# A change to a kernel

A Trainium2 kernel in raw Bass. Each change is traced through the code before it is run; then its result is given, and at the end why.

## The inputs

From the reference program:

~~~python
D_MODEL = 1024
BATCH = 1
SEQ = 256
DEPTH = 2
ROPE_THETA = 10000.0
MLA_HEADS = 8
MLA_NOPE_DIM = 64
MLA_ROPE_DIM = 32
MLA_V_DIM = 64
MLA_Q_RANK = 768
MLA_KV_RANK = 256
Q_BLOCK = 128
NSA_HEADS = 8
NSA_GROUPS = 2
NSA_HEADS_PER_GROUP = NSA_HEADS // NSA_GROUPS
NSA_HEAD_DIM = 64
CMP_BLOCK = 32
CMP_STRIDE = 16
CMP_HIDDEN = 2 * NSA_HEAD_DIM
SEL_BLOCK = 64
SEL_TOPN = 16
WINDOW = 512
NSA_Q_CHUNK = 64
FORCE_SCORE = 1e9
PEER_HEADS = 8
PEER_KEY_DIM = 128
PEER_N_KEYS = 128
PEER_N_EXPERTS = PEER_N_KEYS * PEER_N_KEYS
PEER_TOPK = 16
PEER_TOKEN_CHUNK = 128
DEEPNORM_ALPHA = (2 * DEPTH) ** 0.25
DEEPNORM_BETA = (8 * DEPTH) ** -0.25
LN_EPS = 1e-5
RMS_EPS = 1e-6
NEG_BIG = -1e30
MLA_MIX = MLA_HEADS * MLA_V_DIM
NSA_MIX = NSA_HEADS * NSA_HEAD_DIM
IN_WIDTHS = (MLA_Q_RANK, MLA_KV_RANK, MLA_ROPE_DIM, NSA_MIX,
             6 * NSA_GROUPS * NSA_HEAD_DIM, 3 * NSA_HEADS, 2 * D_MODEL)
IN_WIDTH = sum(IN_WIDTHS)
kernel_name = "hybrid_mla_nsa_peer_deepnorm"
~~~

The reference program's inputs, by name, type and shape:

~~~text
x: float32 [1, 256, 1024]
positions: int32 [1, 256]
ln_in_g: float32 [1024]
ln_in_b: float32 [1024]
w_in: float32 [2, 1024, 4408]
mla_q_norm: float32 [2, 768]
mla_w_uq: float32 [2, 768, 768]
mla_kv_norm: float32 [2, 256]
mla_w_ukv: float32 [2, 256, 1024]
nsa_cmp_k_pe: float32 [2, 32, 64]
nsa_cmp_k_w1: float32 [2, 2048, 128]
nsa_cmp_k_w2: float32 [2, 128, 64]
nsa_cmp_v_pe: float32 [2, 32, 64]
nsa_cmp_v_w1: float32 [2, 2048, 128]
nsa_cmp_v_w2: float32 [2, 128, 64]
w_branch_mla: float32 [2, 512, 1024]
w_branch_nsa: float32 [2, 512, 1024]
w_out: float32 [2, 1024, 1024]
ln1_g: float32 [2, 1024]
ln1_b: float32 [2, 1024]
peer_w_query: float32 [2, 1024, 1024]
peer_sub_keys: float32 [2, 8, 2, 128, 64]
peer_u: float32 [2, 16384, 1024]
peer_v: float32 [2, 16384, 1024]
ln2_g: float32 [2, 1024]
ln2_b: float32 [2, 1024]
~~~

## The kernel

This version passes the check below. Parts that the changes do not touch are left out, as marked.

~~~python
from contextlib import ExitStack
import numpy as np
import concourse.bass as bass
from concourse import mybir
F32 = mybir.dt.float32
F32R = mybir.dt.float32r
I32 = mybir.dt.int32
U32 = mybir.dt.uint32
BF16 = mybir.dt.bfloat16
ALU = mybir.AluOpType
ACT = mybir.ActivationFunctionType
AX = mybir.AxisListType
P = 128
SEQ, D, DEPTH = 256, 1024, 2
TT = SEQ // P
DK = D // P
HEADS = 8
NOPE, ROPE, VDIM = 64, 32, 64
QKD = NOPE + ROPE
Q_RANK, KV_RANK = 768, 256
HD = 64
GROUPS = 2
CMP_BLOCK, CMP_STRIDE = 32, 16
NCMP = (SEQ - CMP_BLOCK) // CMP_STRIDE + 1
NKEYS, TOPK = 128, 16
ALPHA = (2 * DEPTH) ** 0.25
LN_EPS, RMS_EPS, NEG = 1e-5, 1e-6, -1e30
MLA_SCALE, NSA_SCALE = QKD ** -0.5, HD ** -0.5
# ... lines 29 to 39 left out
GW = GROUPS * HD
COLS_A = [(C_NQ, 512), (C_KV, GW), (C_KV + 2 * GW, GW), (C_KV + 4 * GW, GW), (C_KV + 5 * GW, GW)]
ROT = HEADS + 3 * GROUPS
# ... lines 43 to 62 left out
TURNS = NT // SLOTS
AHEAD = 3
assert NT % SLOTS == 0 and FRONT % SLOTS == 0
A_LAT, A_RMS, A_B, A_HID, A_KCVC, A_CS, A_ATT, A_BR, A_PQ, A_SCR, A_U, A_G = (
# ... lines 67 to 70 left out
NACC = 256
R_RMS, R_HID, R_KCVC, R_CS, R_O, R_SCR, R_G = 0, 2, 3, 4, 6, 14, 22
NREADY = R_G + SEQ // 4
# ... lines 74 to 81 stand in the diff
OPEN = 1
UNITS = [("mla", 0), ("mla", 1), ("sel", 0), ("win", 0), ("sel", 1), ("win", 1)]
NU = len(UNITS) * TT
O_OF = [0, 1, 2, 2, 3, 3]
def unit(u):
    tt, i = divmod(u, len(UNITS))
# ... lines 88 to 93 stand in the diff
        self.apart = apart
    def link(self, ins):
        ins.then_inc(self.sem, 1)
        self.n += 1
        self.eng.wait_ge(self.sem, self.base + self.n)
        if self.apart is not None:
            self.eng.sem_inc(self.apart, 1)
# ... lines 101 to 103 left out
    def settle(self):
        self.eng.wait_ge(self.sem, self.base + self.n)
        if self.apart is not None:
            self.eng.sem_inc(self.apart, 1)
    def end(self):
        assert self.n == self.per_pass, (self.n, self.per_pass)
def build(nc, t, out):
    with ExitStack() as ctx:
        def sem(name):
            return ctx.enter_context(nc.semaphore(name))
        base = 16512
        def at(name, shape, dt, offset):
            return nc.alloc_sbuf_tensor_at(name, shape, dt, offset=base + offset)
        K = 1024
# ... lines 118 to 127 left out
        qT = at("qT", [P, HEADS, SEQ], F32, 32 * K)
        kT = at("kT", [P, HEADS, SEQ], F32, 40 * K)
        ln_par = at("ln_par", [P, 2, D], F32, 40 * K)
        rot = at("rot", [P, TT, ROT, HD], F32, 48 * K)
        mix = at("mix", [P, 2, 2, 512], F32, 48 * K)
        v_win = at("v_win", [P, TT, GW], F32, 55 * K)
        v_sel = at("v_sel", [P, TT, GW], F32, 56 * K)
# ... lines 135 to 147 stand in the diff
        scr = at("scr", [P, 16, 2 * NKEYS], F32, 112 * K)
        o = 128 * K
        xs = at("xs", [P, TT, D], F32, o)
        xT_hi = at("xT_hi", [P, DK, SEQ], F32R, o + 8 * K)
        xT_lo = at("xT_lo", [P, DK, SEQ], F32R, o + 16 * K)
# ... lines 153 to 161 left out
        def small(name, shape, dt=F32):
            size = int(np.prod(shape[1:])) * (2 if dt == BF16 else 4)
            got = at(name, shape, dt, where[0])
            where[0] += (size + 31) // 32 * 32
            assert base + where[0] <= 229344
            return got
# ... lines 168 to 170 left out
        ident_r = small("ident_r", [P, P], F32R)
        causal_r = small("causal_r", [P, P], F32R)
        cmask = small("cmask", [P, TT, NCMP])
# ... lines 174 to 205 left out
        negmax = small("negmax", [P, 2, 4])
        sums = small("sums", [P, 2, 4])
        recip = small("recip", [P, 2, 4])
        cs = small("cs", [P, TT, HEADS, 16])
        cst = small("cst", [P, TT, 3, HEADS])
        lat_g = small("lat_g", [P, 8])
# ... lines 212 to 218 stand in the diff
        freq = small("freq", [P, 48])
        ang = at("ang", [P, 4, TT, 48], F32, 0)
        warm = small("warm", [P, 2])
        acc = ctx.enter_context(nc.psum_tensor("acc", [P, 2, 512], F32))
        tr = ctx.enter_context(nc.psum_tensor("tr", [P, 2, 512], F32))
        wide = ctx.enter_context(nc.psum_tensor("wide", [P, TT, 1024], F32))
# ... lines 225 to 228 left out
        acc_ready = sem("acc_ready")
        acc_read = [sem("acc_read0"), sem("acc_read1")]
        tr_ready = sem("tr_ready")
        tr_read = [sem("tr_read0"), sem("tr_read1")]
# ... lines 233 to 274 left out
        whole_ready = sem("whole_ready")
# ... lines 276 to 284 left out
        apart = sem("apart")
        block = ctx.enter_context(nc.Block())
        @block.sync
        def _(sp):
# ... lines 289 to 294 left out
            def load(l, src, first, turns):
                with sp.Fori(0, turns) as q:
                    for s in range(SLOTS):
                        turn = l * TURNS + (q + first // SLOTS)
# ... lines 299 to 363 left out
        def _(act):
# ... lines 365 to 371 left out
            def tr_copy(l, i, dst, src):
                act.wait_ge(tr_ready, l * NTR + i + 1)
                nc.scalar.activation(dst, src, ACT.Identity).then_inc(tr_read[i % 2], 1)
# ... lines 375 to 379 left out
            nc.scalar.activation(causal_r[:], causal[:], ACT.Identity).then_inc(masks_ready, 1)
# ... lines 381 to 383 left out
            with act.Fori(0, DEPTH) as l:
# ... lines 385 to 387 left out
                def transposed_hi(first, hi_first, dst):
                    for g in range(4):
                        act.wait_ge(tr_ready, l * NTR + first + g + 1)
                        nc.scalar.activation(dst(g), tr[:, (first + g) % 2].rearrange("p (c t) -> p c t", c=4),
                                             ACT.Identity).then_inc(tr_hi, 1)
# ... lines 393 to 396 left out
                for c in range(N_LAT):
                    tile_used(l, (T_LAT + c) // SLOTS, (T_LAT + c) % SLOTS)
                    nc.scalar.activation(sq[:, c], acc[:, c % 2, :SEQ], ACT.Square).then_inc(sq_done, 1)
# ... lines 400 to 408 left out
                for tt in range(TT):
                    nc.scalar.activation(ngate[:, tt], acc[:, tt, 2 * GW + ROPE:WB], ACT.Sigmoid).then_inc(ngate_ready, 1)
                for n in range(T_UKV, T_MG):
                    tile_step(l, n)
                def gate_copy(c, split=True):
                    n, use = MG_TILE[c], MG_USE[c]
                    tile_used(l, n // SLOTS, n % SLOTS)
                    nc.scalar.activation(gates[:, c], acc[:, use % 2, :SEQ], ACT.Identity).then_inc(acc_read[use % 2], 1)
# ... lines 417 to 424 left out
                def heads_copy(i, part, width, bank, scale=1.0):
                    act.wait_ge(tr_ready, l * NTR + i + 1)
                    nc.scalar.activation(part, tr[:width, bank].rearrange("p (h t) -> p h t", h=4), ACT.Identity,
                                         scale=scale).then_inc(tr_read[bank], 1)
                for first, dst in ((X_Q, qT), (X_K, kT)):
# ... lines 430 to 439 stand in the diff
                nc.scalar.activation(hid[:], acc[:, A_HID % 2, :2 * GROUPS * NCMP].rearrange("p (c n) -> p c n", c=2),
                                     ACT.Gelu).then_inc(acc_read[A_HID % 2], 1)
                gate_copy(5)
                for tt in range(TT):
                    act.wait_ge(cmp_shifted, l * TT + tt + 1)
                    nc.scalar.activation(cs[:, tt, :, :NCMP], cs[:, tt, :, :NCMP], ACT.Exp).then_inc(cmp_exp, 1)
# ... lines 446 to 451 left out
                def copy_o(oi):
                    act.wait_ge(acc_ready, l * NREADY + R_O + oi + 1)
                    tt, i = divmod(oi, 4)
                    bank = O_USE[oi] % 2
                    nc.scalar.activation(oT_hi[:, i // 2, 2 * (i % 2):2 * (i % 2) + 2, tt * P:(tt + 1) * P],
                                         acc[:, bank, :256].rearrange("p (c t) -> p c t", c=2), ACT.Identity).then_inc(o_hi, 1)
                def copy_pT(u):
                    for kb, i in enumerate(unit(u)[4]):
                        if i % 2 == 0:
                            tr_copy(l, i, pT[:, u % 2, kb], tr[:, 0])
                def exp_scores(u):
                    tt = unit(u)[2]
                    if u >= 2:
# ... lines 465 to 473 stand in the diff
                for u in range(NU + 1):
                    if u + 1 < NU:
# ... lines 476 to 484 left out
                for b in range(2):
                    act.wait_ge(acc_read[b], OPEN + l * (NACC // 2) + A_BR // 2)
# ... lines 487 to 490 left out
                for q in range(4):
# ... lines 492 to 494 left out
                    nc.scalar.activation(xT_hi[:, 2 * q:2 * q + 2], mix[:, q % 2, 0].rearrange("p (f t) -> p f t", f=2),
                                         ACT.Identity).then_inc(mix_hi, 1)
                for n in range(T_OUT, T_PQ):
                    tile_step(l, n)
                transposed_hi(X_XT2, 4, xT_part)
                warm_up(ACT.Gelu, l * 2 + 2)
                with act.Fori(0, N_PQ // SLOTS) as i:
                    for e in range(SLOTS):
                        tile_used(l, (i + (T_PQ + e) // SLOTS), (T_PQ + e) % SLOTS)
# ... lines 504 to 515 stand in the diff
                    nc.scalar.activation(big[:, i * 2 + e // JB, :, e % JB], acc[:, e % 2, :SEQ].rearrange("p (g t) -> p g t", t=TB),
                                         ACT.Gelu).then_inc(acc_read[e % 2], 1)
                def after_gelu(i, e):
                    n = T_U + e + AHEAD
                    split_hi(l, (i * 2 + n // SLOTS), n % SLOTS)
                with act.Fori(0, NKEYS // 8 - 1) as i:
                    for e in range(8):
                        gelu_tile(i, e)
# ... lines 524 to 530 stand in the diff
                        after_gelu(NKEYS // 8 - 1, e)
                def distances(i, e):
                    act.wait_ge(differences_ready, l * NG + (i * HOTS + (e + 1)))
# ... lines 534 to 551 left out
                def split_w_hi(i, c, s):
                    nc.scalar.activation(w_hi[:, s].rearrange("p (g t) -> p g t", t=TB), big[:, i + c // JB, :, c % JB],
                                         ACT.Identity).then_inc(w_hi_done, 1)
                for b in range(2):
                    act.wait_ge(acc_read[b], OPEN + l * (NACC // 2) + NACC // 2)
# ... lines 557 to 566 left out
        def _(dve):
# ... lines 568 to 574 left out
            def tr_copy(l, i, dst, src):
                dve.wait_ge(tr_ready, l * NTR + i + 1)
                nc.vector.tensor_copy(dst, src).then_inc(tr_read[i % 2], 1)
# ... lines 578 to 632 left out
            with dve.Fori(0, DEPTH) as l:
                st = Steps(dve, dve_step, l * DVE_STEPS, DVE_STEPS)
# ... lines 635 to 645 left out
                def rotate(dst, src, cos, sin, heads, width, tmp_a, tmp_b, release=None):
# ... lines 647 to 650 left out
                    half = [P, heads, h]
# ... lines 652 to 668 left out
                nc.vector.tensor_scalar(var[:, 0:TT], acc[:, 0, 0:TT], 1.0 / Q_RANK, RMS_EPS, ALU.mult,
                                        ALU.add).then_inc(acc_read[0], 1)
                dve.wait_ge(acc_ready, l * NREADY + R_RMS + 2)
                st.link(nc.vector.tensor_scalar(var[:, TT:2 * TT], acc[:, 1, 0:TT], 1.0 / KV_RANK, RMS_EPS, ALU.mult, ALU.add))
                nc.vector.tensor_copy(gsum[:, 0:TT], acc[:, 1, 0:TT]).then_inc(acc_read[1], 1)
# ... lines 674 to 679 left out
                for tt in range(TT):
                    nc.vector.tensor_scalar(q_tok[:, tt].rearrange("p (a h) d -> p a (h d)", a=2),
                                            wide[:, tt].rearrange("p (a c) -> p a c", a=2)[:, :, :384],
                                            rstd[:, tt:tt + 1], MLA_SCALE, ALU.mult, ALU.mult).then_inc(wide_read[tt], 1)
# ... lines 684 to 688 left out
                for tt in range(TT):
                    dve.wait_ge(ngate_ready, l * TT + tt + 1)
                    pair = acc[:, tt, :GW].rearrange("p (g d) -> p g d", g=GROUPS)
                    nc.vector.tensor_copy(cmp_tok[:, tt, 1], pair.unsqueeze(2).broadcast_to([P, GROUPS, 2, HD]))
                    nc.vector.tensor_copy(v_sel[:, tt], acc[:, tt, GW:2 * GW])
                    nc.vector.tensor_copy(kr[:, tt], acc[:, tt, 2 * GW:2 * GW + ROPE]).then_inc(acc_read[tt], 1)
# ... lines 695 to 697 left out
                for tt in range(TT):
                    kv = wide[:, tt].rearrange("p (h d) -> p h d", d=NOPE + VDIM)
                    nc.vector.tensor_scalar(k_tok[:, tt, :, :NOPE], kv[:, :, :NOPE], rstd[:, TT + tt:TT + tt + 1], None, ALU.mult)
                    nc.vector.tensor_scalar(v_mla[:, tt], kv[:, :, NOPE:], rstd[:, TT + tt:TT + tt + 1], None,
                                            ALU.mult).then_inc(wide_read[tt], 1)
                    tile_step(l, T_MG + tt)
                for tt in range(TT):
# ... lines 705 to 708 left out
                    dve.wait_ge(acc_read[tt], OPEN + l * (NACC // 2) + (A_B + tt) // 2 + 1)
                    st.link(rotate(kr[:, tt:tt + 1], kr[:, tt:tt + 1], cos_m[:, tt], sin_m[:, tt], 1, ROPE, rope_a, rope_b))
                    nc.vector.tensor_copy(k_tok[:, tt, :, NOPE:], kr[:, tt:tt + 1].broadcast_to(
                        [P, HEADS, ROPE])).then_inc(qk_ready, 1)
# ... lines 713 to 716 left out
                tile_used(l, n // SLOTS, n % SLOTS)
                for tt in range(TT):
                    def release():
# ... lines 720 to 736 stand in the diff
                for c in range(2):
                    for par in range(2):
                        rows = slice(par * HD, par * HD + HD)
                        for g in range(GROUPS):
                            src = bass.AP(cmpT[rows, 2 * c + g].tensor, cmpT[rows, 2 * c + g].offset + par,
                                          [cmpT[rows, 2 * c + g].ap[0], [2, 16], [CMP_STRIDE, NCMP]])
                            ins = nc.vector.tensor_tensor(
                                blk[rows, c, :, g * NCMP:(g + 1) * NCMP], src,
                                pe[rows, c].unsqueeze(2).broadcast_to([HD, 16, NCMP]), ALU.add)
                            ins.then_inc(blk_ready, 1)
# ... lines 747 to 765 stand in the diff
                tile_step(l, MG_TILE[6])
                for tt in range(TT):
                    e = cs[:, tt, :, :NCMP]
                    dve.wait_ge(cmp_exp, l * TT + tt + 1)
                    st.link(nc.vector.tensor_reduce(cst[:, tt, 1], e, AX.X, ALU.add))
# ... lines 771 to 774 left out
                    nc.vector.tensor_tensor(e, e, cst[:, tt, 2].unsqueeze(2).broadcast_to(m3),
                                            ALU.mult).then_inc(cmp_ready, 1)
# ... lines 777 to 780 left out
                def largest(u):
                    keys_n = (unit(u)[2] + 1) * P
# ... lines 783 to 785 left out
                def weights_out(u):
                    kind, hg, tt, oi, trs = unit(u)
# ... lines 788 to 800 left out
                def output_lo(oi):
# ... lines 802 to 805 left out
                    nc.vector.tensor_tensor(oT_lo[part], acc[:, bank, :256].rearrange("p (c t) -> p c t", c=2),
                                            oT_hi[part].bitcast(F32), ALU.subtract).then_inc(acc_read[bank], 1)
# ... lines 808 to 824 left out
                for q in range(4):
                    for e in range(2):
# ... lines 827 to 831 left out
                        nc.vector.tensor_tensor(mix[:, q % 2, e].rearrange("p (f t) -> p f t", f=2),
                                                acc[:, e].rearrange("p (f t) -> p f t", f=2),
                                                gates[:, 8 * e + 2 * q:8 * e + 2 * q + 2], ALU.mult).then_inc(acc_read[e], 1)
# ... lines 835 to 837 left out
                    for e in range(2):
                        dve.wait_ge(acc_read[e], OPEN + l * (NACC // 2) + A_BR // 2 + q + 1)
                    nc.vector.tensor_tensor(mix[:, q % 2, 0], mix[:, q % 2, 0], mix[:, q % 2, 1], ALU.add).then_inc(mix_sum, 1)
# ... lines 841 to 844 left out
                def add_and_norm(nth, last_tile, use, request, loads, meanwhile=None):
                    for tt in range(TT):
# ... lines 847 to 850 left out
                        nc.vector.scalar_tensor_tensor(out=xs[:, tt], in0=xs[:, tt], scalar=ALPHA, in1=wide[:, tt],
                                                       op0=ALU.mult, op1=ALU.add).then_inc(wide_read[tt], 1)
                        dve.wait_ge(wide_read[tt], OPEN + l * NWIDE + use + 1)
                        statistics(tt, st)
                        normalise(tt, 5 * l + request + tt, loads, st, meanwhile if tt == TT - 1 else None)
                add_and_norm(0, T_PQ - 1, W_OUT, R_LN1, l * 64 + 64, lambda: tile_step(l, T_PQ - AHEAD))
                transposed_lo(X_XT2, 4, x_part(xT_hi), x_part(xT_lo))
                for n in range(T_PQ - AHEAD + 1, T_PQ):
                    tile_step(l, n)
# ... lines 860 to 869 stand in the diff
                    unit_places = picks[:, 0:2].rearrange("p a t (h k) -> p a (t h) k", k=TOPK)[:, :, i]
                    unit_gates = picks[:, 2].rearrange("p t (h k) -> p (t h) k", k=TOPK)[:, i]
                    stages = [
                        [lambda: nc.vector.tensor_copy(r_s[:].rearrange("p a n -> p (a n)"), scr[:, i])],
                        [lambda p=p: nc.vector.max(r_v[:, p, 0:8], r_s[:, p]) for p in range(2)],
                        [lambda p=p: nc.vector.match_replace(r_s2[:, p], r_v[:, p, 0:8], r_s[:, p], LOWEST) for p in range(2)]
                        + [lambda p=p: nc.vector.max_index(r_i[:, p, 0:8], r_v[:, p, 0:8], r_s[:, p]) for p in range(2)],
                        [lambda p=p: nc.vector.max(r_v[:, p, 8:16], r_s2[:, p]) for p in range(2)],
                        [lambda: nc.vector.tensor_tensor(
                            r_c[:].rearrange("p (a b) -> p a b", a=TOPK), r_v[:, 0].unsqueeze(2).broadcast_to(kk),
                            r_v[:, 1].unsqueeze(1).broadcast_to(kk), ALU.add)]
                        + [lambda p=p: nc.vector.max_index(r_i[:, p, 8:16], r_v[:, p, 8:16], r_s2[:, p]) for p in range(2)],
                        [lambda: nc.vector.max(r_best[:, 0:8], r_c[:]), lambda: nc.vector.tensor_copy(r_if[:], r_i[:])],
                        [lambda: nc.vector.match_replace(r_c2[:], r_best[:, 0:8], r_c[:], LOWEST),
                         lambda: nc.vector.max_index(r_pos[:, 0:8], r_best[:, 0:8], r_c[:])],
                        [lambda: nc.vector.max(r_best[:, 8:16], r_c2[:])],
                        [lambda: nc.vector.max_index(r_pos[:, 8:16], r_best[:, 8:16], r_c2[:]),
                         lambda: nc.vector.tensor_scalar(unit_gates, r_best[:], r_best[:, 0:1], None, ALU.subtract)],
                        [lambda: nc.vector.tensor_scalar(r_ab[:, 0], r_pos[:], 4, None, ALU.logical_shift_right),
                         lambda: nc.vector.tensor_scalar(r_ab[:, 1], r_pos[:], 15, None, ALU.bitwise_and)],
                        [lambda: nc.vector.tensor_copy(r_abf[:], r_ab[:])],
                        [lambda: nc.vector.tensor_tensor(
                            r_eq[:], r_abf[:].unsqueeze(3).broadcast_to(k2),
                            iota[:, :TOPK].unsqueeze(1).unsqueeze(1).broadcast_to(k2), ALU.is_equal)],
                        [lambda: nc.vector.tensor_tensor(
                            r_eq[:], r_eq[:], r_if[:].unsqueeze(2).broadcast_to(k2), ALU.mult)],
                        [lambda: nc.vector.tensor_reduce(unit_places, r_eq[:], AX.X, ALU.add)],
                    ]
                    assert sum(map(len, stages)) == ROUTE_STEPS
                    split_after = [round((len(stages) - 1) * (e + 0.5) / 8) for e in range(8)]
# ... lines 900 to 932 stand in the diff
                    dve.wait_ge(tr_read[b], OPEN + l * (NTR // 2) + NTR // 2)
                dve.sem_inc(apart, 1)
                def gated_rows(i, e):
                    dve.wait_ge(apart_j_ready, l * NG + (i * HOTS + (e + 1)))
                    nc.vector.scalar_tensor_tensor(
                        out=hot_j[:, e % HOTS], in0=wide[:, e % HOTS // 2, 512 * (e % 2):512 * (e % 2) + 512].rearrange("p (t j) -> p t j", t=4),
                        scalar=0.0, in1=picksT[:, 2, bass.ds(i * (4 * HOTS) + 4 * e, 4)].unsqueeze(2).broadcast_to([P, 4, P]),
                        op0=ALU.is_equal, op1=ALU.mult).then_inc(hot_j_ready, 1)
                def gate_gelu(i, e):
                    dve.wait_ge(acc_ready, l * NREADY + R_G + 1 + (i * HOTS + e))
                    part = big[:, :, bass.ds(i * HOTS + e, 1)].rearrange("p a g j t -> p (a g) j t")
                    nc.vector.tensor_tensor(part, acc[:, e % 2].rearrange("p (t a j) -> p a j t", t=TB, j=JB), part,
                                            ALU.mult).then_inc(acc_read[e % 2], 1)
# ... lines 946 to 955 left out
                def split_w_lo(i, c, s):
                    dve.wait_ge(w_hi_done, l * NKEYS + (i * SLOTS + (c + 1)))
# ... lines 958 to 960 left out
                for b in range(2):
                    dve.wait_ge(acc_read[b], OPEN + l * (NACC // 2) + NACC // 2)
# ... lines 963 to 976 left out
        def _(pe_):
            mm = nc.tensor.matmul
# ... lines 979 to 984 left out
            def wide_free(l, use):
                for tt in range(TT):
                    pe_.wait_ge(wide_read[tt], OPEN + l * NWIDE + use)
# ... lines 988 to 995 left out
            def rows_tile(s, ah, al, first, last, width, offsets, tts=range(TT)):
                for tt in tts:
                    tok = slice(tt * P, (tt + 1) * P)
# ... lines 999 to 1010 left out
            with pe_.Fori(0, DEPTH) as l:
# ... lines 1012 to 1048 left out
                for q in range(N_B):
# ... lines 1050 to 1052 left out
                    for kk in range(2):
                        k = 2 * q + kk
                        c = slice(kk * WB, (kk + 1) * WB)
                        for tt in range(TT):
                            tok = slice(tt * P, (tt + 1) * P)
# ... lines 1058 to 1080 left out
                def transpose_heads(use, sources, rows):
                    tr_free(l, use)
                    pe_.sem_inc(apart, 1)
                    for j, src in enumerate(sources):
                        ins = nc.tensor.transpose(tr[:rows, use % 2, j * P:(j + 1) * P], src, ident[:])
                    ins.then_inc(tr_ready, 1)
                for c in range(MG_EARLY, 4):
                    gate_tile(c)
                pe_.wait_ge(qk_ready, l * TT + TT)
                for use, src in ((X_Q, q_tok), (X_K, k_tok)):
                    for g in range(4):
# ... lines 1092 to 1102 stand in the diff
                gate_tile(4)
                pe_.wait_ge(w1_loaded, l * 16 + 16)
                pe_.wait_ge(blk_ready, l * 8 + 8)
                acc_free(l, A_HID)
                nb = GROUPS * NCMP
                for c in range(2):
                    for r in range(16):
                        ins = mm(acc[:, A_HID % 2, c * nb:(c + 1) * nb], w1[:, c, r], blk[:, c, r], start=r == 0, stop=r == 15)
                ins.then_inc(acc_ready, 1)
                gate_tile(5)
# ... lines 1113 to 1119 stand in the diff
                ins.then_inc(acc_ready, 1)
# ... lines 1121 to 1131 stand in the diff
                    pe_.wait_ge(cmp_ready, l * TT + tt + 1)
                    for hg in range(2):
                        transpose_heads(X_PC + 2 * tt + hg, [cs[:, tt, 4 * hg + j, :NCMP] for j in range(4)], NCMP)
                def scores(u):
                    kind, hg, tt, oi, trs = unit(u)
                    keys_n = (tt + 1) * P
                    if u < 2:
                        pe_.wait_ge(wide_read[u], OPEN + l * NWIDE + W_OUT)
                    else:
# ... lines 1141 to 1156 stand in the diff
                    pe_.wait_ge(p_ready, l * NU + u + 1)
                    for kb, use in enumerate(trs):
                        transpose_heads(use, [sc[:, u % 2, h, kb * P:(kb + 1) * P] for h in range(4)], P)
                def outputs(u):
                    kind, hg, tt, oi, trs = unit(u)
# ... lines 1162 to 1170 left out
                    if kind == "sel":
                        if hg == 0:
                            for b in range(2):
                                pe_.wait_ge(tr_read[b], OPEN + l * (NTR // 2) + X_PC // 2 + tt + 1)
# ... lines 1175 to 1177 left out
                    for kb, use in enumerate(trs):
                        pe_.wait_ge(tr_read[use % 2], OPEN + l * (NTR // 2) + use // 2 + 1)
                    for kb in range(tt + 1):
                        last = kind != "sel" and kb == tt
                        pt = pT[:, u % 2, kb].rearrange("p (h t) -> p h t", h=4)
                        if kind == "mla":
                            for h in range(4):
                                ins = mm(out(h), v_mla[:, kb, 4 * hg + h], pt[:, h], start=kb == 0 and h < 2, stop=last,
                                         skip_group_check=True)
# ... lines 1187 to 1190 left out
                    if kind != "sel":
                        ins.then_inc(acc_ready, 1)
# ... lines 1193 to 1202 left out
                for b in range(2):
                    pe_.wait_ge(acc_read[b], OPEN + l * (NACC // 2) + A_BR // 2)
# ... lines 1205 to 1231 left out
                pe_.sem_inc(apart, 1)
                with pe_.Fori(0, N_PQ // SLOTS) as i:
                    for e in range(SLOTS):
                        s, q = (T_PQ + e) % SLOTS, (T_PQ + e) // SLOTS
                        pe_.wait_ge(acc_read[e % 2], OPEN + l * (NACC // 2) + (i * 2 + (A_PQ + e) // 2))
                        tile_ready(l, (i + q), s)
                        columns_tile(s, xT_hi, xT_lo, e % 2)
                pe_.wait_ge(keys_loaded, l * 16 + 16)
                for b in range(2):
                    pe_.wait_ge(acc_read[b], OPEN + l * (NACC // 2) + A_SCR // 2)
# ... lines 1242 to 1253 stand in the diff
                    tile_ready(l, (i * 2 + q), s)
                    columns_tile(s, xT_hi, xT_lo, e % 2)
                def apart_j(tt, i, e, fresh):
                    dst = wide[:, e // 2, 512 * (e % 2):512 * (e % 2) + 512].rearrange("p (t j) -> p t j", t=4)
                    ins = mm(dst, places_b[:, tt], next_b[:, bass.ds(i * (4 * HOTS) + 4 * e, 4)].unsqueeze(2).broadcast_to([P, 4, P]),
                             start=fresh, stop=not fresh, skip_group_check=True)
                    if fresh:
                        ins = mm(dst, ones_b[0:1], minus_iota[0:1].unsqueeze(1).broadcast_to([1, 4, P]),
                                 start=False, stop=True, skip_group_check=True)
                    ins.then_inc(apart_j_ready, 1)
# ... lines 1264 to 1280 stand in the diff
                    pe_.wait_ge(acc_read[e % 2], OPEN + l * (NACC // 2) + (i * 2 + (A_G + e) // 2))
                    pe_.wait_ge(hot_i_ready, l * NG + (i * HOTS + (e + 1)))
                    pe_.wait_ge(hot_j_ready, l * NG + (i * HOTS + (e + 1)))
                    for r in range(4):
                        ins = mm(acc[:, e % 2, r * P:(r + 1) * P], hot_i[:, e, r], hot_j[:, e, r], start=True, stop=True)
                    ins.then_inc(acc_ready, 1)
# ... lines 1287 to 1291 left out
                half = NG // HOTS // TT
# ... lines 1293 to 1298 left out
                pe_.sem_inc(apart, 1)
                def v_tile(i, e, first, last, tts=range(TT)):
                    s, q = (T_V + e) % SLOTS, (T_V + e) // SLOTS
                    pe_.wait_ge(w_lo_done, l * NKEYS + (i * SLOTS + (e + 1)))
# ... lines 1303 to 1312 left out
DVE_STEPS = 74
# ... lines 1314 to 1317 left out
    def columns(w, first, width=P):
# ... lines 1319 to 1374 left out
~~~

## The check

Each version is built for the chip and then run in the instruction-level simulator with its race detector on. The run must end, and the outputs must be finite and agree with the reference within bounds. A version can fail by a data race, a semaphore race, a deadlock, NaN or inf, wrong values, a read of memory that it has not written, or a refusal by the build. The simulator fills memory that was never written with NaN and refuses most reads of bytes that still belong to an earlier tile. The race detector takes semaphore waits and drains, with what follows from them, as order. Queue order serves between TensorE's matmuls and transposes, except in the row-tile case below; on another engine it does not order a compute instruction's write after an earlier compute instruction's read, whatever the distance. It also counts as data races, when nothing orders them, two engines on one PSUM bank and 32-partition quadrant, reads included; two matmuls from different row tiles of one tiling mode into one bank and quadrant; and two Pool instructions in which different Q7 cores both read or both write the same 16 partitions, the cores being counted from each operand's start partition. A wait on an engine's compute instruction covers its earlier compute instructions. Most reads of SBUF or PSUM bytes last written under another tensor's name are refused, padding included.

## Change 1, to the kernel above

~~~diff
--- before.py
+++ after.py
@@ -74,8 +74,8 @@
 NG = SEQ // 4
 HOTS = 4
 JB, TB = 4, 4
-X_XT, X_Q, X_K, X_NQ, X_KT, X_CD, X_PC, X_AT, X_XT2, X_PK = 0, 4, 8, 12, 16, 18, 20, 24, 42, 46
-NTR = 48
+X_XT, X_Q, X_K, X_NQ, X_KT, X_CD, X_PC, X_AT, X_XT2, X_PK = 0, 4, 8, 12, 14, 16, 18, 22, 40, 44
+NTR = 46
 W_UQ, W_UKV, W_A, W_OUT, W_V = range(5)
 NWIDE = 5
 R_LAT, R_LN1, R_LN2 = TT, TT + 1, 2 * TT + 1
@@ -88,6 +88,8 @@
     kind, hg = UNITS[i]
     tr = [X_AT + u] if tt == 0 else [X_AT + 6 + 2 * (u - 6), X_AT + 7 + 2 * (u - 6)]
     return kind, hg, tt, tt * 4 + O_OF[i], tr
+def place_of(u, h):
+    return h if unit(u)[0] == "mla" else 2 * (h % 2) + h // 2
 class Steps:
     def __init__(self, eng, sem, base, per_pass, apart=None):
         self.eng, self.sem, self.base, self.per_pass, self.n = eng, sem, base, per_pass, 0
@@ -135,13 +137,14 @@
         cmp_tok = at("cmp_tok", [P, TT, 2, GROUPS, 2, HD], F32, 57 * K)
         rope_a = at("rope_a", [P, ROT * HD], F32, 61 * K)
         rope_b = at("rope_b", [P, ROT * HD], F32, 61 * K + 3584)
-        nqT = at("nqT", [HD, HEADS, SEQ], F32, 68 * K)
-        nkT = at("nkT", [HD, 4, SEQ], F32, 76 * K)
+        nqT = at("nqT", [P, HEADS // 2, SEQ], F32, 68 * K)
+        nkT = at("nkT", [P, 4, SEQ], F32, 76 * K)
         cmpT = at("cmpT", [P, 4, SEQ], F32, 80 * K)
         blk = at("blk", [P, 2, 16, GROUPS * NCMP], F32, 84 * K)
         w1 = at("w1", [P, 2, 16, P], F32, 0)
         gates = at("gates", [P, 16, SEQ], F32, 88 * K)
         sq = at("sq", [P, 8, SEQ], F32, 104 * K)
+        nk_tok = at("nk_tok", [P, TT, 4, 2, HD], F32, 104 * K)
         sc = at("sc", [P, 2, 4, SEQ], F32, 104 * K)
         pT = at("pT", [P, 2, 2, 512], F32, 112 * K)
         pcT = at("pcT", [16, HEADS, SEQ], F32, 120 * K)
@@ -212,7 +215,7 @@
         pe = small("pe", [P, 2, 16])
         w2 = small("w2", [P, 2, HD])
         hid = small("hid", [P, 2, GROUPS * NCMP])
-        kc = small("kc", [HD, GROUPS * NCMP])
+        kc = small("kc", [P, GROUPS * NCMP])
         vc = small("vc", [16, GROUPS, HD])
         pos_i = small("pos_i", [P, TT], I32)
         pos_f = small("pos_f", [P, TT])
@@ -430,10 +433,8 @@
                     for g in range(4):
                         tt, hg = divmod(g, 2)
                         heads_copy(first + g, dst[:QKD, 4 * hg:4 * hg + 4, tt * P:(tt + 1) * P], QKD, g % 2)
-                for g in range(0, 4, 2):
-                    tt, hg = divmod(g, 2)
-                    heads_copy(X_NQ + g, nqT[:, 4 * hg:4 * hg + 4, tt * P:(tt + 1) * P], HD, 0, NSA_SCALE)
-                heads_copy(X_KT, nkT[:, :, 0:P], HD, 0)
+                heads_copy(X_NQ, nqT[:, :, 0:P], P, 0, NSA_SCALE)
+                heads_copy(X_KT, nkT[:, :, 0:P], P, 0)
                 heads_copy(X_CD, cmpT[:, :, 0:P], P, 0)
                 gate_copy(4)
                 act.wait_ge(acc_ready, l * NREADY + R_HID + 1)
@@ -465,9 +466,10 @@
                         act.wait_ge(tr_ready, l * NTR + unit(u - 2)[4][-1] + 1)
                     act.wait_ge(max_ready, l * NU + u + 1)
                     for h in range(4):
+                        p = place_of(u, h)
                         ins = nc.scalar.activation(sc[:, u % 2, h, :(tt + 1) * P],
-                                                   wide[:, u % 2, 256 * h:256 * h + (tt + 1) * P],
-                                                   ACT.Exp, bias=negmax[:, u % 2, h:h + 1],
+                                                   wide[:, u % 2, 256 * p:256 * p + (tt + 1) * P],
+                                                   ACT.Exp, bias=negmax[:, u % 2, p:p + 1],
                                                    accum_out=sums[:, u % 2, h:h + 1])
                     ins.then_inc(exp_ready, 1)
                 exp_scores(0)
@@ -504,12 +506,10 @@
                         nc.scalar.activation(pqT[:, i * SLOTS + e], acc[:, e % 2, :SEQ],
                                              ACT.Identity).then_inc(acc_read[e % 2], 1)
                         split_hi(l, (i + (T_PQ + e + AHEAD) // SLOTS), (T_PQ + e + AHEAD) % SLOTS)
-                for i in range(8):
-                    c, p = divmod(i, 2)
-                    act.wait_ge(acc_ready, l * NREADY + R_SCR + i + 1)
-                    nc.scalar.activation(scr[:, 4 * c:4 * c + 4, p * P:(p + 1) * P],
-                                         acc[:, p].rearrange("p (u n) -> p u n", u=4),
-                                         ACT.Identity).then_inc(acc_read[p], 1)
+                for c in range(4):
+                    act.wait_ge(acc_ready, l * NREADY + R_SCR + 2 * c + 1)
+                    nc.scalar.activation(scr[:, 4 * c:4 * c + 4, 0:P], acc[:, 0].rearrange("p (u n) -> p u n", u=4),
+                                         ACT.Identity).then_inc(acc_read[0], 1)
                 def gelu_tile(i, e):
                     n = T_U + e
                     tile_used(l, (i * 2 + n // SLOTS), n % SLOTS)
@@ -524,7 +524,7 @@
                         after_gelu(i, e)
                 for e in range(8):
                     gelu_tile(NKEYS // 8 - 1, e)
-                    if e == 0:
+                    if e == 1:
                         act.wait_ge(best_ready, l + 1)
                         nc.scalar.activation(picks[:, 2], picks[:, 2], ACT.Exp).then_inc(gate_exp, 1)
                     if e < 7:
@@ -720,17 +720,15 @@
                         nc.vector.tensor_copy(v_win[:, tt], wide[:, tt, ROT * HD:]).then_inc(wide_read[tt], 1)
                     st.link(rotate(rot[:, tt], wide[:, tt, :ROT * HD].rearrange("p (h d) -> p h d", d=HD),
                                    cos_n[:, tt], sin_n[:, tt], ROT, HD, rope_a, rope_b, release))
+                    nc.vector.tensor_copy(nk_tok[:, tt], rot[:, tt, HEADS + GROUPS:].unsqueeze(2).broadcast_to([P, 4, 2, HD]))
                     nc.vector.tensor_copy(cmp_tok[:, tt, 0], rot[:, tt, HEADS:HEADS + GROUPS].unsqueeze(2).broadcast_to(
                         [P, GROUPS, 2, HD])).then_inc(tok_ready, 1)
                 for c in range(MG_EARLY, 4):
                     tile_step(l, MG_TILE[c])
-                for g in range(1, 4, 2):
-                    tt, hg = divmod(g, 2)
-                    dve.wait_ge(tr_ready, l * NTR + X_NQ + g + 1)
-                    nc.vector.tensor_scalar(nqT[:, 4 * hg:4 * hg + 4, tt * P:(tt + 1) * P],
-                                            tr[:HD, 1].rearrange("p (h t) -> p h t", h=4), NSA_SCALE, None,
-                                            ALU.mult).then_inc(tr_read[1], 1)
-                tr_copy(l, X_KT + 1, nkT[:, :, P:], tr[:HD, 1].rearrange("p (h t) -> p h t", h=4))
+                dve.wait_ge(tr_ready, l * NTR + X_NQ + 2)
+                nc.vector.tensor_scalar(nqT[:, :, P:], tr[:, 1].rearrange("p (h t) -> p h t", h=4), NSA_SCALE, None,
+                                        ALU.mult).then_inc(tr_read[1], 1)
+                tr_copy(l, X_KT + 1, nkT[:, :, P:], tr[:, 1].rearrange("p (h t) -> p h t", h=4))
                 tr_copy(l, X_CD + 1, cmpT[:, :, P:], tr[:, 1].rearrange("p (h t) -> p h t", h=4))
                 for b in range(2):
                     dve.wait_ge(tr_read[b], OPEN + l * (NTR // 2) + (X_CD + 1) // 2 + 1)
@@ -747,19 +745,23 @@
                 tile_step(l, MG_TILE[4])
                 dve.wait_ge(acc_ready, l * NREADY + R_KCVC + 1)
                 b = A_KCVC % 2
-                st.link(nc.vector.tensor_copy(kc[:], acc[:HD, b, 0:GROUPS * NCMP]))
+                st.link(nc.vector.tensor_copy(kc[:], acc[:, b, 0:GROUPS * NCMP]))
                 nc.vector.tensor_copy(vc[:NCMP], acc[:NCMP, b, 64:64 + GROUPS * HD].rearrange(
                     "p (g d) -> p g d", g=GROUPS)).then_inc(acc_read[b], 1)
                 tile_step(l, MG_TILE[5])
                 m3 = [P, HEADS, NCMP]
-                for tt in range(TT):
-                    b = (A_CS + tt) % 2
-                    dve.wait_ge(acc_ready, l * NREADY + R_CS + tt + 1)
+                dve.wait_ge(acc_ready, l * NREADY + R_CS + 2)
+                for tt in range(TT):
+                    for par in range(2):
+                        ins = nc.vector.tensor_tensor(
+                            cs[:, tt, par::2, :NCMP], acc[:, par, tt * 64:tt * 64 + 64].rearrange("p (h n) -> p h n", n=16)[:, :, :NCMP],
+                            cmask[:, tt].unsqueeze(1).broadcast_to([P, 4, NCMP]), ALU.add)
+                        if tt == TT - 1:
+                            ins.then_inc(acc_read[par], 1)
+                for par in range(2):
+                    dve.wait_ge(acc_read[par], OPEN + l * (NACC // 2) + A_CS // 2 + 1)
+                for tt in range(TT):
                     e = cs[:, tt, :, :NCMP]
-                    nc.vector.tensor_tensor(
-                        e, acc[:, b, :HEADS * 16].rearrange("p (h n) -> p h n", n=16)[:, :, :NCMP],
-                        cmask[:, tt].unsqueeze(1).broadcast_to(m3), ALU.add).then_inc(acc_read[b], 1)
-                    dve.wait_ge(acc_read[b], OPEN + l * (NACC // 2) + (A_CS + tt) // 2 + 1)
                     st.link(nc.vector.tensor_reduce(cst[:, tt, 0], e, AX.X, ALU.max))
                     nc.vector.tensor_tensor(e, e, cst[:, tt, 0].unsqueeze(2).broadcast_to(m3),
                                             ALU.subtract).then_inc(cmp_shifted, 1)
@@ -860,10 +862,14 @@
                 with dve.Fori(0, N_PQ // SLOTS) as i:
                     for e in range(SLOTS):
                         split_lo(l, (i + (T_PQ + e + AHEAD) // SLOTS), (T_PQ + e + AHEAD) % SLOTS)
+                for c in range(4):
+                    dve.wait_ge(acc_ready, l * NREADY + R_SCR + 2 * c + 2)
+                    nc.vector.tensor_copy(scr[:, 4 * c:4 * c + 4, P:], acc[:, 1].rearrange("p (u n) -> p u n", u=4)
+                                          ).then_inc(acc_read[1], 1)
                 for b in range(2):
-                    dve.wait_ge(acc_read[b], OPEN + l * (NACC // 2) + A_SCR // 2 + 1)
+                    dve.wait_ge(acc_read[b], OPEN + l * (NACC // 2) + A_U // 2)
                 dve.sem_inc(apart, 1)
-                def route(i, turn=None):
+                def route(i, turn, splits):
                     rt = Steps(dve, route_step, (l * 16 + i) * ROUTE_STEPS, ROUTE_STEPS, apart)
                     kk = [P, TOPK, TOPK]
                     k2 = [P, 2, TOPK, TOPK]
@@ -900,33 +906,30 @@
                     for g, stage in enumerate(stages):
                         for ins in stage:
                             rt.mark(ins())
-                        for e in range(8):
-                            if turn is not None and split_after[e] == g:
+                        for e in splits:
+                            if split_after[e - splits[0]] == g:
                                 after_route(turn, e)
                         rt.settle()
                     rt.end()
                 def after_route(i, e):
                     n = T_U + e + AHEAD
                     split_lo(l, (i * 2 + n // SLOTS), n % SLOTS)
-                route(0)
-                for b in range(2):
-                    dve.wait_ge(acc_read[b], OPEN + l * (NACC // 2) + A_U // 2)
-                dve.sem_inc(apart, 1)
+                route(0, 0, range(1))
                 with dve.Fori(0, NKEYS // 8 - 1) as i:
-                    route(i + 1, i)
+                    route(i + 1, i, range(1, 9))
                 nc.vector.tensor_copy(gsum[:, 0:1], gsum[:, 0:1]).then_inc(best_ready, 1)
                 nc.vector.tensor_copy(places_b[:], picks[:, 1]).then_inc(whole_ready, 1)
-                after_route(NKEYS // 8 - 1, 0)
                 dve.wait_ge(gate_exp, l + 1)
                 g = picks[:, 2].rearrange("p t (h k) -> p (t h) k", k=TOPK)
                 st.link(nc.vector.tensor_reduce(gsum[:], g, AX.X, ALU.add))
                 st.link(nc.vector.reciprocal(gsum[:], gsum[:]))
                 nc.vector.tensor_tensor(g, g, gsum[:].unsqueeze(2).broadcast_to([P, TT * HEADS, TOPK]),
                                         ALU.mult).then_inc(picks_ready, 1)
+                after_route(NKEYS // 8 - 1, 1)
                 tr_copy(l, X_PK, picksT[:, 0:2], tr[:, X_PK % 2].rearrange("p (k t) -> p k t", k=2))
-                after_route(NKEYS // 8 - 1, 1)
+                after_route(NKEYS // 8 - 1, 2)
                 tr_copy(l, X_PK + 1, picksT[:, 2], tr[:, (X_PK + 1) % 2, :SEQ])
-                for e in range(2, 7):
+                for e in range(3, 7):
                     after_route(NKEYS // 8 - 1, e)
                 tile_used(l, (T_V - 1) // SLOTS, (T_V - 1) % SLOTS)
                 for b in range(2):
@@ -1092,11 +1095,10 @@
                         tt, hg = divmod(g, 2)
                         transpose_heads(use + g, [src[:, tt, 4 * hg + j] for j in range(4)], QKD)
                 pe_.wait_ge(tok_ready, l * TT + TT)
-                for g in range(4):
-                    tt, hg = divmod(g, 2)
-                    transpose_heads(X_NQ + g, [rot[:, tt, 4 * hg + j] for j in range(4)], HD)
-                for tt in range(TT):
-                    transpose_heads(X_KT + tt, [rot[:, tt, HEADS + GROUPS + j] for j in range(4)], HD)
+                for tt in range(TT):
+                    transpose_heads(X_NQ + tt, [rot[:, tt, 2 * j:2 * j + 2].rearrange("p a d -> p (a d)") for j in range(4)], P)
+                for tt in range(TT):
+                    transpose_heads(X_KT + tt, [nk_tok[:, tt, j].rearrange("p a d -> p (a d)") for j in range(4)], P)
                 for tt in range(TT):
                     transpose_heads(X_CD + tt, [cmp_tok[:, tt, c, g].rearrange("p a d -> p (a d)")
                                                 for c in range(2) for g in range(GROUPS)], P)
@@ -1113,7 +1115,8 @@
                 pe_.wait_ge(acc_read[A_HID % 2], OPEN + l * (NACC // 2) + A_HID // 2 + 1)
                 acc_free(l, A_KCVC)
                 b = A_KCVC % 2
-                mm(acc[:HD, b, 0:nb], w2[:, 0], hid[:, 0], start=True, stop=True)
+                for half in range(2):
+                    mm(acc[half * HD:(half + 1) * HD, b, 0:nb], w2[:, 0], hid[:, 0], start=True, stop=True)
                 for g in range(GROUPS):
                     ins = mm(acc[:NCMP, b, 64 + g * HD:64 + (g + 1) * HD], hid[:, 1, g * NCMP:(g + 1) * NCMP], w2[:, 1],
                              start=True, stop=True)
@@ -1121,11 +1124,14 @@
                 pe_.wait_ge(acc_read[b], OPEN + l * (NACC // 2) + A_KCVC // 2 + 1)
                 for tt in range(TT):
                     acc_free(l, A_CS + tt)
-                    for h in range(HEADS):
-                        g = h // 4
-                        ins = mm(acc[:, (A_CS + tt) % 2, h * 16:h * 16 + NCMP], nqT[:, h, tt * P:(tt + 1) * P],
-                                 kc[:, g * NCMP:(g + 1) * NCMP], start=True, stop=True)
-                    ins.then_inc(acc_ready, 1)
+                for i in range(HEADS):
+                    tt, pair = divmod(i, 4)
+                    for par in range(2):
+                        g, half = pair // 2, slice(par * HD, par * HD + HD)
+                        ins = mm(acc[:, par, i * 16:i * 16 + NCMP], nqT[half, pair, tt * P:(tt + 1) * P],
+                                 kc[half, g * NCMP:(g + 1) * NCMP], start=True, stop=True)
+                        if i == HEADS - 1:
+                            ins.then_inc(acc_ready, 1)
                 gate_tile(6)
                 gate_tile(7)
                 for tt in range(TT):
@@ -1141,16 +1147,24 @@
                         pe_.wait_ge(exp_ready, l * NU + u - 1)
                     tok = slice(tt * P, (tt + 1) * P)
                     banks = wide[:, u % 2].rearrange("p (b h k) -> p b h k", b=2, h=2)
-                    for b in range(2):
+                    def masked(b):
+                        return mm(banks[:, b, :, keys_n - P:keys_n], ident_r[:], causal_r[:].unsqueeze(1).broadcast_to([P, 2, P]),
+                                  start=False, stop=True, skip_group_check=True)
+                    if kind == "mla":
+                        for b in range(2):
+                            for h in range(2):
+                                mm(banks[:, b, h, :keys_n], qT[:QKD, 4 * hg + 2 * b + h, tok], kT[:QKD, 4 * hg + 2 * b + h, :keys_n],
+                                   start=h == 0, stop=False, skip_group_check=True)
+                            ins = masked(b)
+                    else:
                         for h in range(2):
-                            if kind == "mla":
-                                q, k = qT[:QKD, 4 * hg + 2 * b + h, tok], kT[:QKD, 4 * hg + 2 * b + h, :keys_n]
-                            else:
-                                q = nqT[:, 4 * hg + 2 * b + h, tok]
-                                k = nkT[:, (0 if kind == "sel" else GROUPS) + hg, :keys_n]
-                            mm(banks[:, b, h, :keys_n], q, k, start=h == 0, stop=False, skip_group_check=True)
-                        ins = mm(banks[:, b, :, keys_n - P:keys_n], ident_r[:], causal_r[:].unsqueeze(1).broadcast_to([P, 2, P]),
-                                 start=False, stop=True, skip_group_check=True)
+                            for b in range(2):
+                                half = slice(b * HD, b * HD + HD)
+                                mm(banks[:, b, h, :keys_n], nqT[half, 2 * hg + h, tok],
+                                   nkT[half, (0 if kind == "sel" else GROUPS) + hg, :keys_n],
+                                   start=h == 0, stop=False, skip_group_check=True)
+                        for b in range(2):
+                            ins = masked(b)
                     ins.then_inc(wide_ready, 1)
                 def transpose_p(u):
                     kind, hg, tt, oi, trs = unit(u)
@@ -1242,12 +1256,14 @@
                 for c in range(4):
                     for p in range(2):
                         acc_free(l, A_SCR + 2 * c + p)
-                        rows = slice(p * HD, (p + 1) * HD)
-                        for r in range(4):
+                    for r in range(4):
+                        for p in range(2):
+                            rows = slice(p * HD, (p + 1) * HD)
                             tt, h = divmod(4 * c + r, HEADS)
                             ins = mm(acc[:, p, r * P:(r + 1) * P], pqT[rows, h, tt * P:(tt + 1) * P], keys[rows, h],
                                      start=True, stop=True)
-                        ins.then_inc(acc_ready, 1)
+                            if r == 3:
+                                ins.then_inc(acc_ready, 1)
                 def u_tile(i, e):
                     s, q = (T_U + e) % SLOTS, (T_U + e) // SLOTS
                     pe_.wait_ge(acc_read[e % 2], OPEN + l * (NACC // 2) + (i * 4 + (A_U + e) // 2))
@@ -1264,17 +1280,17 @@
                 with pe_.Fori(0, NKEYS // 8 - 1) as i:
                     for e in range(8):
                         u_tile(i, e)
-                pe_.wait_ge(whole_ready, 4 + l + 1)
-                wide_free(l, W_V)
                 for e in range(8):
                     u_tile(NKEYS // 8 - 1, e)
-                    if e == 1:
+                    if e == 2:
                         pe_.wait_ge(best_ready, l + 1)
                         transpose_heads(X_PK, [picks[:, a, tt] for a in range(2) for tt in range(TT)], P)
-                    if e == 2:
+                    if e == 3:
                         pe_.wait_ge(picks_ready, l + 1)
                         transpose_heads(X_PK + 1, [picks[:, 2, tt] for tt in range(TT)], P)
-                    if e == 3:
+                    if e == 4:
+                        pe_.wait_ge(whole_ready, 4 + l + 1)
+                        wide_free(l, W_V)
                         for q in range(HOTS):
                             apart_j(0, 0, q, True)
                 def gates_of(i, e):
~~~

### Trace

1. Hunks in order.
   - Constants: X_KT..X_PK renumbered, NTR 48 to 46.
   - `place_of` added.
   - nqT becomes [P,4,SEQ], nkT [P,4,SEQ]; nk_tok added at 104K; kc becomes [P,30].
   - ACT: one copy each for X_NQ and X_KT. The exp reads place p. scr copies bank 0 only. The gate Exp moves to e==1.
   - DVE: nk_tok copy, bank 1 head copies, kc on 128 partitions, cs from two banks, scr bank 1 copies. The route splits shift by one.
   - PE: paired transposes, kc twice, cs and scores and scr by row halves. The whole_ready/wide_free waits and the X_PK transposes move later.

2. Transpose numbering. NQ is 12,13; KT 14,15; CD 16,17; PC 18..21; AT 22..39 (6 + 12 = 18 uses); XT2 40..43; PK 44,45; total 46. Every start is even, so bank parity holds. tr_read advances 23 per bank per layer, which is NTR//2. ACT copies 12, 14, 16 from bank 0 and DVE copies 13, 15, 17 from bank 1, in the order in which PE makes them. The DVE wait `(X_CD + 1) // 2 + 1` is 9, and uses 0,2,..,16 are nine. Counts agree.

3. Layout of nqT. Transposing `rot[:, tt, 2 * j:2 * j + 2]` flattened puts head 2j in rows 0-63 and head 2j+1 in rows 64-127. nk_tok repeats each key head twice, so both halves of nkT hold the same key. `rot[:, tt, HEADS + GROUPS:]` is heads 10..13: sel g0, g1, win g0, g1, matching index `(0 or GROUPS) + hg`. Operand halves start on the same partition, 0 or 64.

4. Does nk_tok (4 KiB, 104-108K) collide with sq or sc? sq is read by PE for the RMS sums, and DVE passes `R_RMS + 2` on acc_ready long before. Those printed waits stand between the sq reads and the nk_tok write. rotate is linked before the nk_tok copy reads rot. The later cmp_tok copy increments tok_ready, which covers nk_tok, so PE's transposes see it. sc is first written in exp_scores(0), behind max_ready, itself behind wide_ready from scores issued after those transposes. Closed. nkT ends at exactly 80K, where cmpT begins; nqT shrinks.

5. nqT and nkT producers before PE reads. DVE waits tr_read on both banks past CD, then increments blk_ready eight times; PE waits `l * 8 + 8`. ACT's copies are covered by tr_read[0]. Closed.

6. kc. Two matmuls with K=128, M=64 write partitions 0-63 and 64-127, columns 0:30: different column tiles, same rows. `start=True` clears bits, not data, over each bank and its quadrants, as the Trainium skill states in its PSUM page, so the following vc matmuls do not damage columns 0:30. DVE reads 128 written partitions. PE waits acc_read at `A_KCVC // 2 + 1`, on the vc copy after the kc link.

7. Compressed scores. i = 4*tt + pair; par 0 (rows 0-63) goes only to bank 0, par 1 only to bank 1. Do two row tiles meet in one bank? At i=0: bank 0 then bank 1; i=3 and i=7 likewise: never. Head 2*pair+par lands at column (4tt+pair)*16, and DVE puts `tt * 64` onward into `par::2`: same heads; group pair//2 is head//4. Two acc_ready increments as before, at i=7; DVE waits R_CS + 2. Each bank gets one acc_read, on tt=1, covering the tt=0 read.
   The counts need A_CS even. The line of values is left out. A uses order of gate 4, HID, gate 5, KCVC, CS after an even base and four gates gives an even A_CS, consistent with the printed pairs; this is not fully proven.
   The two link calls remain, so the 74 steps stand.

8. Selected and window scores. Bank b gets only row half b, for h = 0, 1; `start=h == 0` opens each bank, h=1 overwrites cleared columns, then masked(b) adds with 128 rows. Could masked(1), full rows, count against the row tile at 64? The check names different row tiles of one tiling mode; a 64-row tile and a full-array tile are different modes. The sequence of 64-row then 128-row matmul into a bank existed for rows 0-63 already; the tile at 64 followed at once by a full one is new. This is a remaining risk, but no stated rule catches it.

9. Places. Local head j = 2h + b sits at 2b + h, and place_of gives 2*(j%2) + j//2 = 2b + h. exp writes sc[h] with negmax[p] and sums[h]; row sums and weights are thus in head order. largest is partly left out; its maxima come from wide, so place order is the natural reading.

10. Router scores. p picks both bank and row half. At r=3, p=0 increments to 2c+1 and p=1 to 2c+2. ACT waits for 2c+1 and reads bank 0; DVE waits for 2c+2 and reads bank 1. Per the Trainium skill's TensorE page, matmuls complete in program order, so each count names finished data. acc_free for both banks precedes each c. Four increments per bank bring both to A_U//2. ACT's next increment of acc_read[1] comes from gelu(0,1), behind u_tile(0,1), which waits for DVE's fourth; no wait has two ways of being met. DVE waits both banks before route(0), covering ACT's half of scr. DVE's own scr writes follow acc_ready, behind all PE reads of pT and pcT.

11. Route splits. route(0) does split 0; loop trip i does e=1..8, indices 8i+1..8i+8, with `split_after[e - splits[0]]` in 0..7. Trip 14 ends at 120 = (15,0); afterwards 1, 2, 3..6. All of 0..126 once. With e=8, n//SLOTS rises by two turns, matching `i * 2`. The step count per route is unchanged.

12. Deadlock at the tail? Split 120 on DVE needs ACT's split_hi after gelu(15,0), hence u_tile(15,0), which needs split 117: done in the same trip. The moved whole_ready wait no longer blocks that tile. ACT then does gelu(15,1) (split 118) and waits best_ready, which DVE posts after split 120. Exp gives gate_exp; DVE posts picks_ready; split 121 needs after_gelu(15,1), next on ACT. PE u_tile(15,2) needs split 119, then X_PK; u_tile(15,3) needs 120, then picks_ready and X_PK+1. DVE copies X_PK before split 122, which needs gelu(15,2): available. u_tile(15,4) needs 121. No cycle.

13. The delayed apart_j still follows whole_ready and wide_free, at e==4, before any gates_of. If big overlays scr at 112K, gelu 112+u needs split 109+u, and `big[:, i * 2 + e // JB, :, e % JB]` spreads each tile over a block of four units; split 109 comes in route(14), after the stage 0 copies of units 0..14, and the splits for u = 12..15, whose block holds unit 15, come after the loop. Closed.

14. Forecast: nothing found fails. The riskiest new access is two row tiles writing PSUM alternately, closed by the bank index equalling the row half (`banks[:, b, h, :keys_n]` with `half = slice(b * HD, b * HD + HD)`). Residual doubt lies in the parity of A_CS and the full-array mask matmul behind row tile 64. A pass is expected.

Verdict before the run: it passes the check (chance of passing: 82 in 100).

### Result

The version passed the check. It also gave the right result on a Trainium2 chip.

## Why change 1 passed

A near version failed with a data race:

~~~text
PsumBankConflict: PSUM bank conflict (core 0): PE WRITE(acc) and the earlier PE WRITE(acc) both use PSUM bank 0, partitions 0-31, and nothing orders them: the earlier instruction is PE instruction #701 and engine PE is only synchronized with PE instructions through #700. PSUM collision: two Tensor Engine matmuls from different row tiles (stationary operands at SBUF partitions 0 and 64, tiling mode 64x128) write the same PSUM bank quadrant (partitions 0-127 and 0-127) without ordering. The PE array runs different row tiles of one tiling mode concurrently; on trn2 this is NRT error 1004 (PSUM_COLLISION) at 4 or more fp32 columns per matmul and silently wrong sums at 1-2 columns.
[cut]
~~~

From that version to this one (the hunks that bear on the fault; 3 others are left out):

~~~diff
--- before.py
+++ after.py
@@ -751,12 +751,16 @@
                 tile_step(l, MG_TILE[5])
                 m3 = [P, HEADS, NCMP]
-                for tt in range(TT):
-                    b = (A_CS + tt) % 2
-                    dve.wait_ge(acc_ready, l * NREADY + R_CS + tt + 1)
+                dve.wait_ge(acc_ready, l * NREADY + R_CS + 2)
+                for tt in range(TT):
+                    for par in range(2):
+                        ins = nc.vector.tensor_tensor(
+                            cs[:, tt, par::2, :NCMP], acc[:, par, tt * 64:tt * 64 + 64].rearrange("p (h n) -> p h n", n=16)[:, :, :NCMP],
+                            cmask[:, tt].unsqueeze(1).broadcast_to([P, 4, NCMP]), ALU.add)
+                        if tt == TT - 1:
+                            ins.then_inc(acc_read[par], 1)
+                for par in range(2):
+                    dve.wait_ge(acc_read[par], OPEN + l * (NACC // 2) + A_CS // 2 + 1)
+                for tt in range(TT):
                     e = cs[:, tt, :, :NCMP]
-                    nc.vector.tensor_tensor(
-                        e, acc[:, b, :HEADS * 16].rearrange("p (h n) -> p h n", n=16)[:, :, :NCMP],
-                        cmask[:, tt].unsqueeze(1).broadcast_to(m3), ALU.add).then_inc(acc_read[b], 1)
-                    dve.wait_ge(acc_read[b], OPEN + l * (NACC // 2) + (A_CS + tt) // 2 + 1)
                     st.link(nc.vector.tensor_reduce(cst[:, tt, 0], e, AX.X, ALU.max))
                     nc.vector.tensor_tensor(e, e, cst[:, tt, 0].unsqueeze(2).broadcast_to(m3),
@@ -1121,8 +1126,8 @@
                     acc_free(l, A_CS + tt)
                 for i in range(HEADS):
-                    for tt in range(TT):
-                        h = i ^ tt
-                        g, half = h // 4, slice(h % 2 * HD, h % 2 * HD + HD)
-                        ins = mm(acc[:, (A_CS + tt) % 2, h * 16:h * 16 + NCMP], nqT[half, h // 2, tt * P:(tt + 1) * P],
+                    tt, pair = divmod(i, 4)
+                    for par in range(2):
+                        g, half = pair // 2, slice(par * HD, par * HD + HD)
+                        ins = mm(acc[:, par, i * 16:i * 16 + NCMP], nqT[half, pair, tt * P:(tt + 1) * P],
                                  kc[half, g * NCMP:(g + 1) * NCMP], start=True, stop=True)
                         if i == HEADS - 1:
~~~

The likeliest break is two 64-row matmuls from different halves of the array meeting in one PSUM bank. Heads are now paired: `nqT[half, pair, ...]` and `kc[half, ...]` start at partition 0 or 64.

This version writes `acc[:, par, i * 16:i * 16 + NCMP]` with `half = slice(par * HD, par * HD + HD)`. Bank 0 receives only rows 0-63, and bank 1 only rows 64-127.

The near version chose the bank by `(A_CS + tt) % 2` and the half by `h % 2` with `h = i ^ tt`. For tt = 0, i = 0 uses rows 0-63 and i = 1 uses rows 64-127, both in one bank. The message reports that pattern: `acc`, bank 0, row tiles 0 and 64, mode 64x128. It names no source line, so this pair is likely; these lines differ, and no printed hunk changes the router-score matmuls into `acc`.

The message and the Trainium skill's PSUM page give the same rule: TensorE order does not protect different row tiles of one mode writing one bank and quadrant.

The reader had to change too. DVE waits for `R_CS + 2`, reads both banks for each tt, and puts even and odd heads into `cs[:, tt, par::2, :NCMP]`. The selected and window scores follow the same rule through `banks[:, b, h, :keys_n]` with `half = slice(b * HD, b * HD + HD)`.

The trace in hindsight. The forecast was right. Step 7 decided it: it asked whether two row tiles meet in one bank and closed on par choosing both bank and half. Step 8 did the same for the scores.



Step 7's even A_CS rests on left-out values; the simulator pass supports the printed counts that use it. Step 8's doubt, the 128-row mask matmul after row tile 64, drew no complaint in the simulator, and the separate chip run gave the right result.

Step 4 takes the readers of sq from unseen lines. Step 9 infers the place order of negmax, since the body of largest is left out. Step 13 guesses that big overlays scr; the allocation of big is not printed.

To carry over. When matmuls are split into 64-row halves of the array, list bank and starting row for each successive matmul, and check that each bank receives one row half until an ordering wait. Then check that the reader's bank and column indices follow the same regrouping.
